# A change to a kernel

A Trainium2 kernel in raw Bass. Each change is traced through the code before it is run; then its result is given, and at the end why.

## The inputs

From the reference program:

~~~python
D_MODEL = 1024
BATCH = 1
SEQ = 256
DEPTH = 2
DEC_BATCH = 8
DEC_SEQ = 1
PAST_LEN = 2048
PAGE_SIZE = 128
N_BRANCH = 4
BRANCH_W = D_MODEL // N_BRANCH
RWKV_N = 64
RWKV_H = BRANCH_W // RWKV_N
RWKV_W_LORA = 32
RWKV_A_LORA = 32
RWKV_G_LORA = 64
RWKV_COLS = 3 * BRANCH_W + RWKV_W_LORA + RWKV_A_LORA + RWKV_G_LORA
RWKV_GN_EPS = 64e-5
ML_DH = 64
ML_H = BRANCH_W // ML_DH
ML_CONV = 4
GLA_H = 4
GLA_DV = BRANCH_W // GLA_H
GLA_DK = GLA_DV // 2
GLA_LORA = 16
GLA_TAU = 16.0
RG_BLOCKS = 4
RG_BW = BRANCH_W // RG_BLOCKS
RG_CONV = 4
RG_C = 8.0
CHUNK = 64
D_FF = 2816
N_EXPERTS = 8
TOP_K = 2
N_DENSE = (DEPTH + 1) // 2
N_MOE = DEPTH // 2
DN_ALPHA = (2 * DEPTH) ** 0.25
DN_BETA = (8 * DEPTH) ** -0.25
LN_EPS = 1e-5
IN_SIZES = (
    RWKV_COLS,
    2 * BRANCH_W,
    BRANCH_W,
    BRANCH_W,
    ML_H,
    ML_H,
    GLA_H * GLA_DK,
    GLA_H * GLA_DK,
    BRANCH_W,
    BRANCH_W,
    GLA_LORA,
    BRANCH_W,
    BRANCH_W,
    N_BRANCH * D_MODEL,
)
~~~

The reference program's inputs, by name, type and shape:

~~~text
x_prompt: float32 [1, 256, 1024]
x_sample: float32 [8, 1, 1024]
state_rwkv_shift: float32 [2, 8, 896]
state_rwkv_S: float32 [2, 8, 4, 64, 64]
state_mlstm_conv: float32 [2, 8, 3, 512]
state_mlstm_C: float32 [2, 8, 4, 64, 64]
state_mlstm_n: float32 [2, 8, 4, 64]
state_mlstm_m: float32 [2, 8, 4]
state_gla_S: float32 [2, 8, 4, 32, 64]
state_rglru_conv: float32 [2, 8, 3, 256]
state_rglru_h: float32 [2, 8, 256]
w_in: float32 [2, 1024, 7320]
b_in: float32 [2, 7320]
rwkv_mu: float32 [2, 896]
rwkv_w0: float32 [2, 256]
rwkv_w_up: float32 [2, 32, 256]
rwkv_a0: float32 [2, 256]
rwkv_a_up: float32 [2, 32, 256]
rwkv_g_up: float32 [2, 64, 256]
rwkv_k_k: float32 [2, 256]
rwkv_k_a: float32 [2, 256]
rwkv_r_k: float32 [2, 4, 64]
rwkv_ln_w: float32 [2, 256]
rwkv_ln_b: float32 [2, 256]
mlstm_conv_w: float32 [2, 4, 512]
mlstm_conv_b: float32 [2, 512]
mlstm_norm_w: float32 [2, 256]
gla_alpha_up: float32 [2, 16, 128]
gla_alpha_b: float32 [2, 128]
gla_norm_w: float32 [2, 256]
rglru_conv_w: float32 [2, 4, 256]
rglru_conv_b: float32 [2, 256]
rglru_wa: float32 [2, 4, 64, 64]
rglru_ba: float32 [2, 256]
rglru_wx: float32 [2, 4, 64, 64]
rglru_bx: float32 [2, 256]
rglru_lambda: float32 [2, 256]
w_branch: float32 [2, 4, 256, 1024]
w_out: float32 [2, 1024, 1024]
ln1_g: float32 [2, 1024]
ln1_b: float32 [2, 1024]
ffn_wg: float32 [1, 1024, 2816]
ffn_wu: float32 [1, 1024, 2816]
ffn_wd: float32 [1, 2816, 1024]
moe_router: float32 [1, 1024, 8]
moe_router_b: float32 [1, 8]
moe_wg: float32 [1, 8, 1024, 2816]
moe_wu: float32 [1, 8, 1024, 2816]
moe_wd: float32 [1, 8, 2816, 1024]
ln2_g: float32 [2, 1024]
ln2_b: float32 [2, 1024]
~~~

## The kernel

This version passes the check below. Parts that the changes do not touch are left out, as marked.

~~~python
from contextlib import ExitStack
import numpy as np
import concourse.bass as bass
from concourse import mybir
F32 = mybir.dt.float32
F32R = mybir.dt.float32r
I32 = mybir.dt.int32
U32 = mybir.dt.uint32
ALU = mybir.AluOpType
ACT = mybir.ActivationFunctionType
AX_X = mybir.AxisListType.X
P = 128
D = 1024
KT = D // P
DEPTH = 2
TP, TD = 256, 8
T = TP + TD
FF = 2816
NE = 8
CH = 64
NC = TP // CH
ALPHA = (2 * DEPTH) ** 0.25
LN_EPS = 1e-5
TR, TK, TV, TLO, TMI, TMQ, TMK, TMV, TGQ, TGK, TMO, TGV, TGG, TRX, TRY = 0, 2, 4, 6, 7, 8, 10, 12, 14, 15, 16, 18, 20, 22, 24
NU = 26
NG = 32
NM = NU + NG
# ... lines 28 to 31 left out
GR = 8
RG, ML, GL, RW = 3, 1, 2, 0
FC = FF // 256
FT = FF // P
# ... lines 36 to 49 left out
    at, = (gate for gate, name in TAILS.items() if name == tail)
# ... lines 51 to 96 left out
HI_SLOT = [0, 1, 2, 3] * 7 + [0, 1, 2] * 2 + [0, 1, 2, 3] * 8
# ... lines 98 to 102 left out
    at = 0
# ... lines 104 to 110 left out
NPAR = _cols()
# ... lines 112 to 118 stand in the diff
        at += n
    return at
NCON = _const_cols()
def constants():
# ... lines 123 to 125 left out
    def put(name, m):
        c[:m.shape[0], CC[name]:CC[name] + m.shape[1]] = m
    b64, b16 = s // 64 == t // 64, s // 16 == t // 16
    put("ident", np.eye(P))
    put("bo", b64 * 1.0)
# ... lines 131 to 136 stand in the diff
    put("mlo", -1.0 * (b64 & ~b16 & (t < s)))
    put("i64", 1.0 * (i[:, None] % 64 == np.arange(64)[None]))
    put("neg", np.where(s <= t, 0.0, -1e30))
# ... lines 140 to 142 left out
    put("reset", np.tile(1.0 * (np.arange(TP) % CH != 0), (P, 1)))
    put("ones", np.ones((P, TP)))
    put("tri", 1.0 * (s < t))
    put("iota", np.tile(np.arange(P), (P, 1)))
    return c
class Steps:
    def __init__(self, nc, ctx, engine, table):
        self.engine = engine
        self.first, self.count, self.sem, self.fired, self.seen = {}, {}, {}, {}, {}
        for name, n in table:
            g = self.group(name, n)
            if g not in self.sem:
                self.sem[g] = ctx.enter_context(nc.semaphore(f"{g}_{engine}"))
# ... lines 156 to 161 left out
    def step(self, name, i=0):
        if RECORD:
            self.seen[name] = self.seen.get(name, 0) + 1
            return self.scratch, 1
        g, first = self.first[name]
        assert self.fired[g] % self.count[g] == first + i, (self.engine, name, i, self.fired[g], self.count[g], first)
        self.fired[g] += 1
        return self.sem[g], 1
    def at(self, name, l, i=0):
        if RECORD:
            return self.scratch, 1
        g, first = self.first[name]
        return self.sem[g], l * self.count[g] + first + i + 1
RECORD = False
PE_TABLE = (
# ... lines 177 to 180 left out
    ("gt.dy", 1), ("n2.var", 1), ("rw.wa", 1), ("rw.g", 1), ("rw.ksum", 1),
    ("rw.bonus", 1), ("rd.dsa", 1), ("rd.dy", 1), ("rw.turn", 1), ("rw.bk", 2),
# ... lines 183 to 189 stand in the diff
    ("rg.sqrt", 1), ("ml.silu", 1), ("ml.exps", 1), ("ml.og", 1), ("gate.tile", 32),
    ("ml.d", 4), ("ml.abs", 1), ("n1.sq", 1), ("n1.sqrt", 1), ("gl.og", 1),
# ... lines 192 to 199 stand in the diff
    ("rg.var", 1), ("rg.out", 1), ("ml.conv", 1), ("ml.rows", 1), ("ml.qk", 1),
    ("ml.dec_rows", 1), ("ml.gcol", 1), ("mg.up", 32), ("ml.sd", 4), ("ml.kw", 4),
# ... lines 202 to 204 left out
    ("rw.mixed", 1), ("gt.kv", 1), ("gt.dec", 1), ("gt.dq", 1), ("gt.dy", 1), ("n2.centred", 1),
    ("n2.var", 1), ("gt.branch", 1), ("rw.sg", 1), ("rw.rk", 1), ("rw.ksum", 1),
    ("rw.bonus", 1), ("rw.cum", 1), ("rw.ops", 1), ("rd.dx", 1), ("rd.sa", 1), ("rd.vk", 1), ("rd.dec", 1), ("rd.dr", 1),
# ... lines 208 to 215 stand in the diff
def mid(ap, n):
    return ap.unsqueeze(1).broadcast_to([ap.shape[0], n, ap.shape[1]])
def program(nc, A, O):
    with ExitStack() as ctx:
        where, end = {}, [SBUF_FIRST]
        def sb(name, shape, dt=F32, at=None):
# ... lines 222 to 225 left out
        def sem(name):
            return ctx.enter_context(nc.semaphore(name))
        pe_of = Steps(nc, ctx, "pe", PE_TABLE)
        act_of = Steps(nc, ctx, "act", ACT_TABLE)
        dve_of = Steps(nc, ctx, "dve", DVE_TABLE)
# ... lines 231 to 233 left out
        act_link, dve_link, tail_link = sem("act_link"), sem("dve_link"), sem("tail_link")
        hi_done, lo_done, x_hi, x_lo = sem("hi_done"), sem("lo_done"), sem("x_hi"), sem("x_lo")
        const_in, router_in, x_in = sem("const_in"), sem("router_in"), sem("x_in")
        par_in, layer_in = sem("par_in"), sem("layer_in")
        ml_state_in, gl_state_in, rw_state_in = sem("ml_state_in"), sem("gl_state_in"), sem("rw_state_in")
        state_out, decoded_out = sem("state_out"), sem("decoded_out")
        slot_in = [sem(f"slot_in{i}") for i in range(XSLOTS)]
        logits_done, rows_turned, rows_hi, rows_lo = sem("logits_done"), sem("rows_turned"), sem("rows_hi"), sem("rows_lo")
        top_known, top_exp, masked, ranked = sem("top_known"), sem("top_exp"), sem("masked"), sem("ranked")
        rounds_known, rows_begun = sem("rounds_known"), sem("rows_begun")
        placed, place_ready, placeT_pe, placeT_ready = sem("placed"), sem("place_ready"), sem("placeT_pe"), sem("placeT_ready")
        rows_gathered, rows_kept = sem("rows_gathered"), sem("rows_kept")
        gathered, gather_kept, gather_split = sem("gathered"), sem("gather_kept"), sem("gather_split")
# ... lines 247 to 252 stand in the diff
        con = sb("con", [P, NCON])
        par = sb("par", [P, NPAR])
        half = sb("half", [P, NPAR])
# ... lines 256 to 258 left out
        X = sb("X", [P, KT, T])
        V8 = sb("V8", [P, KT, T])
        small = sb("small", [P, 612])
        count_i = sb("count_i", [1, 4], I32)
        SQ8 = sb("SQ8", [P, KT, T])
        BIG = sb("BIG", [P, (NU + GR + KT) * T])
# ... lines 265 to 271 left out
        WH = sb("WH", [P, AHEAD, SLOT], F32R, at=where["BIG"])
# ... lines 273 to 291 left out
        MG = BIG[:, (NU + GR) * T:(NU + GR + KT) * T].rearrange("p (n t) -> p n t", t=T)
        mA = ctx.enter_context(nc.psum_tensor("mA", [P, 4, 512], F32))
        mW = ctx.enter_context(nc.psum_tensor("mW", [P, 4, 512], F32))
# ... lines 295 to 301 stand in the diff
            return pc(name, i, lo, hi, half)
# ... lines 303 to 320 left out
        n0 = sm(2, TD)
# ... lines 322 to 327 left out
        lam4 = sm(2)
# ... lines 329 to 405 left out
        YE = ar(D)
        PGT = ar(2, T)
# ... lines 408 to 411 left out
        class Weight:
# ... lines 413 to 428 left out
            def lo(self, half):
                return lo_done, 2 * self.split + half + 1
# ... lines 431 to 442 left out
        of_pair, of_up, of_out, of_ffn = {}, {}, {}, []
        for l in range(DEPTH):
            for n, item in enumerate(PAIRS):
                if item[0] == "u":
                    source, user = A["w_in"][l, item[1] // 2], pe_of.at("u.tile", l, 2 * n + 1)
                else:
                    _, g, q = item
# ... lines 450 to 463 left out
        def halves_of(ap, half):
            return ap[:, SLOT // 2 * half:SLOT // 2 * half + SLOT // 2]
        def landed(m, j):
            k = j % XSLOTS
# ... lines 468 to 473 stand in the diff
            eng.wait_ge(rounds_known, 1)
            return eng.value_load(count_i[0:1, 0:1], min_val=NE // 2 - 1, max_val=3 * (NE // 2) - 1)
        @block.sync
        def _(sp):
            sp.dma_start(X[:, :, :], A["x"]).then_inc(x_in, 16)
            for i, w in enumerate(weights):
                if w.freed:
                    sp.wait_ge(*w.freed)
                sp.dma_start(w.raw, w.source).then_inc(slot_in[w.slot], 16)
                if i == 1:
                    sp.dma_start(con[:, :], A["const"]).then_inc(const_in, 16)
            def load_expert(m, row, j):
                sp.wait_ge(*used(m, j - XSLOTS))
                if j in (XSLOTS, PAIR):
                    sp.sem_inc(rows_begun, 1)
                sp.dma_start(expert_slot(j), A["moe"][bass.ds(row + ROW[j % PAIR], 1), :, :].rearrange("a p n -> (a p) n"))\
                    .then_inc(slot_in[j % XSLOTS], 16)
            sp.wait_ge(decoded_out, 16 * DECODED * DEPTH)
            for j in range(XSLOTS):
                load_expert(0, 0, j)
            tail = last_pair(sp)
# ... lines 495 to 497 left out
                    load_expert(m, rows[j // PAIR], j)
# ... lines 499 to 515 stand in the diff
                    pool.dma_start(dst, A[src][l]).then_inc(layer_in, 16)
# ... lines 517 to 528 left out
        numbers, emptied = {}, []
# ... lines 530 to 536 left out
        for l in range(DEPTH):
            tiles = gates = ups = 0
# ... lines 539 to 559 left out
        def pair_of(kind, l, i=0):
# ... lines 561 to 563 left out
        def acc(kind, l, i):
            return mA[:, numbers[kind, l, i] % 4, 0:T]
        def ff_acc(c, i):
            return (mW, mA)[c % 2][:, i, 0:T]
        def filler(work, table):
            def fill(point):
                for _ in range(table.get(point, 0)):
                    next(work)
                if point == "rest":
# ... lines 573 to 578 stand in the diff
                act.wait_ge(*used(m, hi_user_before(j)))
                nact.activation(WH[:, HI_SLOT[j % PAIR], :], expert_slot(j), ACT.Copy).then_inc(weights_hi, 1)
            def keep_rows(n, part):
                act.wait_ge(rows_gathered, 2 * n + (part + 1))
                nact.activation(YE[:, 512 * part:512 * part + 512], mW[:, 3 - part, :], ACT.Copy).then_inc(rows_kept, 1)
# ... lines 584 to 599 left out
            tail = last_pair(act)
# ... lines 601 to 605 left out
            def experts(m, last):
                for u in range(2):
# ... lines 608 to 643 left out
                    nact.activation(YE, WF[:, 0:1024], ACT.Copy).then_inc(down_kept, 1)
# ... lines 645 to 650 left out
        def _(act):
            nact = nc.scalar
            linked = [0]
            def link(ins):
                linked[0] += 1
                ins.then_inc(act_link, 1)
# ... lines 657 to 662 stand in the diff
            act.wait_ge(x_in, 16)
            for half in range(2):
                round_x(half)
            for l in range(DEPTH):
                act.wait_ge(par_in, 16 * (l + 1))
                if l:
                    act.wait_ge(state_out, 16 * STORES * l)
                    act.wait_ge(decoded_out, 16 * DECODED * l)
                act.wait_ge(*dve_of.at("u.half", l))
                def squares(name, tiles):
                    act.wait_ge(*dve_of.at(f"{name}.centred", l))
                    nact.activation(OT[:, tiles, :], OO[:, tiles, :], ACT.Square).then_inc(*act_of.step(f"{name}.sq"))
# ... lines 675 to 679 left out
                def tail(gate):
# ... lines 681 to 699 left out
                def streamed():
                    u = gate = split = 0
                    for n, item in enumerate(PAIRS):
# ... lines 703 to 711 left out
                        for q in range(2):
# ... lines 713 to 717 left out
                            else:
# ... lines 719 to 721 left out
                                nact.activation(GT[:, gate % GR, :], acc("gate", l, gate), ACT.Tanh, scale=0.5,
                                                bias=hc("bgate", KT * item[1] + 2 * item[2] + q))\
# ... lines 724 to 844 left out
                store(O["rS"][l], SS[:, :, NC, :])
# ... lines 846 to 869 stand in the diff
                    w = of_ffn[i]
# ... lines 871 to 873 left out
                    nact.activation(w.rounded, w.raw, ACT.Copy).then_inc(hi_done, 2)
                if l == 0:
                    act.wait_ge(*dve_of.at("rw.branch", l))
# ... lines 877 to 895 left out
        def moe_vector(dve, v, link, linked):
            MUL, ADD, SUB, MAX, EQ = ALU.mult, ALU.add, ALU.subtract, ALU.max, ALU.is_equal
# ... lines 898 to 965 left out
            tail = last_pair(dve)
# ... lines 967 to 969 left out
                    ins = v.tensor_scalar(PL[:, i, :], C("iota"), RANK[:, i, bass.ds(n, 1)], None, EQ)
# ... lines 971 to 975 left out
# ... lines 976 to 984 stand in the diff
                                XEH[:, u, 4 * part:4 * part + 4, :].bitcast(F32), SUB).then_inc(gather_split, 1)
# ... lines 986 to 994 left out
            dve.sem_inc(scatter_added, 1)
# ... lines 996 to 1035 left out
            with dve.Fori(0, tail) as m:
                experts(m, False)
# ... lines 1038 to 1044 stand in the diff
            v = nc.vector
            linked = [0, 0]
            def link(ins):
                linked[0] += 1
                links[0] += 1
                own = linked[0]
                ins.then_inc(dve_link, 1)
                between[0](f"link{links[0]}")
                dve.wait_ge(dve_link, own)
            def done(ins, name, i=0):
                ins.then_inc(*dve_of.step(name, i))
                dve.wait_ge(*dve_of.at(name, layer[0], i))
            layer, links, between = [0], [0], [None]
            MUL, ADD, SUB, MAX = ALU.mult, ALU.add, ALU.subtract, ALU.max
# ... lines 1059 to 1188 left out
            def streamed():
                l, up, n, behind = layer[0], 0, 0, []
                for item in STREAM:
# ... lines 1192 to 1210 left out
                    _, g, q2 = item
# ... lines 1212 to 1228 left out
            def head_norm(fill, name, tiles, eps):
                l = layer[0]
                fill(f"{name}.mean")
                dve.wait_ge(*pe_of.at(f"{name}.mean", l))
                done(v.tensor_tensor(OO[:, tiles, :], OO[:, tiles, :], mW[:, 0:2, 0:T], SUB), f"{name}.centred")
                fill(f"{name}.var")
                dve.wait_ge(*pe_of.at(f"{name}.var", l))
                done(v.tensor_scalar(OT[:, tiles, :], mW[:, 2:4, 0:T], eps, None, ADD), f"{name}.var")
                fill(f"{name}.sqrt")
                dve.wait_ge(*act_of.at(f"{name}.sqrt", l))
                link(v.reciprocal(OT[:, tiles, :], OT[:, tiles, :]))
# ... lines 1240 to 1246 stand in the diff
                fill = filler(streamed(), DVE_FILL)
                links[0], between[0] = 0, fill
# ... lines 1249 to 1260 stand in the diff
                dve.wait_ge(*act_of.at("u.tile", l, 1))
# ... lines 1262 to 1314 left out
                v.tensor_tensor_scan(row(0), C("ones", TP, 4), f[:, 0:TP], 0.0, MUL, ADD)
# ... lines 1316 to 1488 left out
                    v.tensor_tensor(QT, NB[:, :, 0:P], mid(C("ident"), 4), ADD)
# ... lines 1490 to 1528 left out
                done(v.tensor_tensor(rr, OO[:, 0:2, :], GG, MUL), "rw.branch")
                fill("rest")
                def split_ffn(i):
# ... lines 1532 to 1560 stand in the diff
                        for q in range(2):
                            ins = v.scalar_tensor_tensor(FTH[:, c % 2, q, :], FTH[:, c % 2, q, :], 1.0,
                                                         ff_acc(c, q), ADD, MUL)
                        link(ins)
                        dve.wait_ge(*pe_of.at("ff.part", l, 2 * c + 1))
# ... lines 1566 to 1568 left out
                        tiles = slice(2 * c, 2 * c + 2)
                        link(v.tensor_copy(HH[:, tiles, :], HF[:, c % 2, :, :]))
                        v.tensor_tensor(HL[:, tiles, :], HF[:, c % 2, :, :], HH[:, tiles, :].bitcast(F32), SUB)\
                            .then_inc(*dve_of.step("ff.hl", c))
                        split_ffn(2 * c + 3)
                    split_ffn(2 * FC + 2)
                    for p in range(4):
# ... lines 1576 to 1595 stand in the diff
                n = P if i < 2 else TD
# ... lines 1597 to 1603 left out
            ones = C("ones", P)
# ... lines 1605 to 1613 left out
            tail = last_pair(pe)
# ... lines 1615 to 1618 left out
                    ins = nc.tensor.transpose(mW[:, 2, P * i:P * i + m], PG[0:m, i, :], C("ident", m, m))
# ... lines 1620 to 1633 left out
                    ins = nc.tensor.transpose(mW[:, 3 - part, P * k:P * k + P], YE[:, f:f + P], C("ident"))
                ins.then_inc(gathered, 1)
            def scatter(n, i, placed):
                pe.wait_ge(scatter_added, n * 4 + (i // 2 + 1))
                for q in range(2):
                    mm(mW[:, 2 + q, 0:T], YE[:, P * (i + q):P * (i + q) + P], placed).then_inc(scattered, 1)
# ... lines 1640 to 1646 left out
            def experts(m, last):
                for u in range(2):
# ... lines 1649 to 1654 left out
                            ins = nc.tensor.transpose(mA[:, 2 + b, P * q:P * q + P], HT[:, b, P * q:P * q + P], C("ident"))
                        ins.then_inc(hidden_turned, 1)
                    def down(c):
# ... lines 1658 to 1662 left out
                        wh, wl = WH[:, HI_SLOT[j], :], expert_low(j)
# ... lines 1664 to 1669 left out
                    def gate_up(c, part):
# ... lines 1671 to 1674 left out
                        wh, wl = WH[:, HI_SLOT[j], :], expert_low(j)
# ... lines 1676 to 1704 left out
            with pe.Fori(tail, tail + 1) as m:
# ... lines 1706 to 1716 stand in the diff
                return nc.tensor.matmul(out, w, x, start=start, stop=stop, skip_group_check=True)
            def turn(out, x, n=P):
                return nc.tensor.transpose(out, x, C("ident", n, n))
            def free(n):
                if n >= 4:
                    pe.wait_ge(*emptied[n - 4])
# ... lines 1723 to 1730 stand in the diff
                    yield
            def split_tile(kind, l, i, w, q, name):
                free(numbers[kind, l, i])
                wh, wl = (x.rearrange("p (k n) -> p k n", k=KT)[:, :, P * q:P * q + P] for x in (w.rounded, w.low))
                for k in range(KT):
                    if q == 0 and k % 4 == 0:
                        pe.wait_ge(*w.lo(k // 4))
# ... lines 1738 to 1742 left out
            def plain_pair(kind, name, l, i0, w, x):
                pe.wait_ge(*w.landed)
# ... lines 1745 to 1762 stand in the diff
                        return mA[:, numbers[name, l, k] % 4, :]
# ... lines 1764 to 1819 left out
                def streamed():
                    n = up = 0
                    for item in STREAM:
                        if item[0] in ("u", "gate"):
                            w = of_pair[l, n]
                            kind, i0 = ("u", 2 * n) if item[0] == "u" else ("gate", 2 * n - NU)
                            if n < PLAIN:
# ... lines 1827 to 1833 stand in the diff
                            continue
                        if item[0] == "tail":
                            yield from tail_of(item[1])
                            continue
                        _, g, q2 = item
                        w = of_up[l, g]
                        if q2 == 0:
                            pe.wait_ge(*w.landed)
                            pe.wait_ge(*dve_of.at({RG: "rg.out", ML: "mt.branch", GL: "gt.branch", RW: "rw.branch"}[g], l))
# ... lines 1843 to 2101 left out
                head_norm("n0", (0, 1))
# ... lines 2103 to 2131 stand in the diff
                            i = 2 * c + part
                            pe.wait_ge(*of_ffn[i].lo(1))
# ... lines 2134 to 2141 stand in the diff
                            ins.then_inc(*pe_of.step("ff.part", i))
                    pe.wait_ge(*dve_of.at("ff.hid", l, FC - 2))
                    for p in range(4):
                        for w in range(3):
                            i = 2 * FC + 3 * p + w
                            pe.wait_ge(*of_ffn[i].lo(1))
                            tiles = range(KT * w, min(KT * w + KT, FT))
                            pe.wait_ge(*dve_of.at("ff.hl", l, tiles[-1] // 2))
                            wh, wl = (x.rearrange("p (k n) -> p k n", k=KT) for x in (of_ffn[i].rounded, of_ffn[i].low))
                            for q in range(2):
                                if w == 0:
                                    free(numbers["d", l, 2 * p + q])
                                for k in tiles:
                                    for a, x in ((wh, HH), (wh, HL), (wl, HH)):
                                        ins = mm(acc("d", l, 2 * p + q), a[:, k % KT, P * q:P * q + P], x[:, k, :],
                                                 k == 0 and a is wh and x is HH, k == FT - 1 and a is wl)
                                if w == 2:
# ... lines 2159 to 2172 stand in the diff
    off = np.concatenate([[0], np.cumsum(IN_SIZES)])
    rw, mqk, mv, mo, mi, mf, gq, gk, gv, gg, ga, rx, ry, gates = off[:14]
# ... lines 2175 to 2194 left out
def lay_out(i):
    f = {k: np.asarray(x) for k, x in i.items()}
    L = DEPTH
# ... lines 2198 to 2205 left out
    bias = np.zeros((L, NM * P), np.float32)
# ... lines 2207 to 2211 left out
    down = np.zeros((3 * KT * P, D), np.float32)
# ... lines 2213 to 2254 left out
OUTS = {"y": (P, KT, T), "h": (DEPTH, P, 2, 9), "rconv": (DEPTH, P, 2, 3, 9), "shift": (DEPTH, P, 7, 9), "m": (DEPTH, 4, 9),
# ... lines 2256 to 2275 left out
    return tuple(np.ascontiguousarray(a) for a in out)
# ... lines 2277 to 2282 left out
    O = {k: nc.dram_tensor(f"out_{k}_dram", shape, F32, kind="ExternalOutput").ap() for k, shape in OUTS.items()}
# ... lines 2284 to 2286 left out
~~~

## The check

Each version is built for the chip and then run in the instruction-level simulator with its race detector on. The run must end, and the outputs must be finite and agree with the reference within bounds. A version can fail by a data race, a semaphore race, a deadlock, NaN or inf, wrong values, a read of memory that it has not written, or a refusal by the build. The simulator fills memory that was never written with NaN and refuses most reads of bytes that still belong to an earlier tile. The race detector takes semaphore waits and drains, with what follows from them, as order. Queue order serves between TensorE's matmuls and transposes, except in the row-tile case below; on another engine it does not order a compute instruction's write after an earlier compute instruction's read, whatever the distance. It also counts as data races, when nothing orders them, two engines on one PSUM bank and 32-partition quadrant, reads included; two matmuls from different row tiles of one tiling mode into one bank and quadrant; and two Pool instructions in which different Q7 cores both read or both write the same 16 partitions, the cores being counted from each operand's start partition. A wait on an engine's compute instruction covers its earlier compute instructions. Most reads of SBUF or PSUM bytes last written under another tensor's name are refused, padding included.

## Change 1, to the kernel above

~~~diff
--- before.py
+++ after.py
@@ -112,7 +112,7 @@
 CC = {}
 def _const_cols():
     at = 0
-    for name, n in (("ident", P), ("mean", 1), ("ones", TP), ("tri", P), ("iota", P), ("eps", 1),
+    for name, n in (("ident", P), ("mean", 1), ("mean4", 1), ("ones", TP), ("tri", P), ("iota", P), ("eps", 1),
                     ("bo", P), ("bom", P), ("mb", 256), ("mk", 256), ("ml16", P), ("mlo", P),
                     ("i64", 64), ("neg", P), ("gv", 256), ("gy", 256), ("gm", 256), ("reset", TP)):
         CC[name] = at
@@ -131,6 +131,7 @@
     put("bom", b64 / 64.0)
     put("eps", np.full((P, 1), 4 * LN_EPS))
     put("mean", np.full((P, 1), 1.0 / D))
+    put("mean4", np.full((P, 1), 2.0 / D))
     put("mb", np.concatenate([-1.0 * (b16 & (s < t)), -1.0 * (b64 & (s <= t))], 1))
     put("mk", np.concatenate([1.0 * (b64 & (s < t)), 1.0 * (b64 & (s <= t))], 1))
     put("ml16", -1.0 * (b16 & (t < s)))
@@ -183,7 +184,7 @@
     ("rw.l", 2), ("rw.p2", 2), ("rw.p4", 2), ("rw.p8", 2), ("rw.q", 2),
     ("rw.et", 2), ("rw.e", 6), ("rw.wt", 2), ("rw.z", 4), ("rw.s", 4),
     ("rw.y", 2), ("n0.mean", 1), ("n0.var", 1), ("mg.out", 8), ("ln.mean", 2),
-    ("ln.var", 2), ("ff.part", 30), ("ff.down", 8),
+    ("ln.delta", 2), ("ln.var", 2), ("ff.part", 30), ("ff.down", 8),
 )
 ACT_TABLE = (
     ("u.tile", 26), ("rg.tanh", 1), ("lg.exp", 1), ("rg.exp", 1), ("rg.gelu", 1),
@@ -192,8 +193,8 @@
     ("gl.exp", 1), ("n2.sq", 1), ("n2.sqrt", 1), ("rw.lora", 1), ("rw.ksq", 1),
     ("rw.wa", 1), ("rw.g", 1), ("rw.ksqrt", 1), ("rw.exp", 1), ("rw.p2", 2),
     ("rw.p4", 2), ("rw.p8", 2), ("rw.et", 2), ("rw.wt", 2), ("n0.sq", 1),
-    ("n0.sqrt", 1), ("ln.sq", 4), ("ln.sqrt", 2), ("ln.half", 2),
-    ("ln.norm", 2), ("ff.tanh", 11),
+    ("n0.sqrt", 1), ("ln.sq", 8), ("ln.dsq", 2), ("ln.sqrt", 2), ("ln.x", 6),
+    ("ff.tanh", 11),
 )
 DVE_TABLE = (
     ("u.half", 1), ("lg.in", 1), ("rg.conv", 1), ("rg.loga", 1), ("rg.gelu_in", 1),
@@ -208,8 +209,8 @@
     ("rd.dy", 1), ("rd.dout", 1), ("rw.turned", 1), ("rw.bk", 2), ("rw.l", 2),
     ("rw.q0", 2), ("rw.q1", 2), ("rw.q2", 2), ("rw.v0", 2), ("rw.e", 6),
     ("rw.z", 4), ("rw.state", 4), ("rw.y", 2), ("n0.centred", 1), ("n0.var", 1),
-    ("rw.branch", 1), ("ms.sum", 4), ("mg.out", 8), ("ln.centred", 4),
-    ("ln.scaled", 4), ("ff.hid", 11), ("ff.hl", 11), ("ff.down", 8),
+    ("rw.branch", 1), ("ms.sum", 4), ("mg.out", 8), ("ln.sum", 2), ("ln.shifted", 2), ("ln.centred", 2),
+    ("ln.squares", 2), ("ln.var", 2), ("ln.scaled", 8), ("ln.x", 2), ("ff.hid", 11), ("ff.hl", 11), ("ff.down", 8),
 )
 def col(ap, n):
     return ap.unsqueeze(2).broadcast_to([ap.shape[0], ap.shape[1], n])
@@ -247,6 +248,7 @@
         weights_used, weights_hi, weights_lo = sem("weights_used"), sem("weights_hi"), sem("weights_lo")
         tanh_done, gated, hidden = sem("tanh_done"), sem("gated"), sem("hidden")
         hidden_turned, turned_hi, turned_lo = sem("hidden_turned"), sem("turned_hi"), sem("turned_lo")
+        last_centred = sem("last_centred")
         down_kept, scattered, scatter_added = sem("down_kept"), sem("scattered"), sem("scatter_added")
         XH, XL = sb("XH", [P, KT, T], F32R), sb("XL", [P, KT, T], F32R)
         slots = sb("slots", [P, SLOTS, SLOT])
@@ -295,7 +297,7 @@
         WF = mW[:, :, :].rearrange("p a b -> p (a b)")
         def C(name, n=P, rows=P):
             return con[0:rows, CC[name]:CC[name] + n]
-        mean_of = C("mean", 1).broadcast_to([P, P])
+        mean_of, mean_of_half = (C(name, 1).broadcast_to([P, P]) for name in ("mean", "mean4"))
         def pc(name, i=0, lo=0, hi=P, src=par):
             return src[lo:hi, PC[name] + i:PC[name] + i + 1]
         def hc(name, i=0, lo=0, hi=P):
@@ -468,6 +470,10 @@
             return slot_in[k], (m * (PAIR // XSLOTS) + (uses0[k] + j // XSLOTS + 1)) * 16
         def used(m, j):
             return weights_used, m * PAIR + (j + 1 + XSLOTS)
+        def x_ready(l, i, p):
+            return act_of.at("ln.x", l, 3 * i + p) if p < 3 else dve_of.at("ln.x", l, i)
+        def shift_bank(l, i):
+            return mA[:, numbers["out", 0, 4] % 4, 0:T] if l == i == 0 else mW[:, 0, 0:T]
         block = ctx.enter_context(nc.Block())
         STORES, DECODED = 7, 5
         def last_pair(eng):
@@ -499,17 +505,17 @@
             with sp.Fori(tail, tail + 1) as m:
                 for j in range(XSLOTS, PAIR):
                     load_expert(m, (NE // 2 - 1) * PAIR, j)
-            sp.wait_ge(*act_of.at("ln.half", 1, 1))
-            sp.dma_start(O["y"][:, 0:4, :], X[:, 0:4, :]).then_inc(state_out, 16)
-            sp.wait_ge(*act_of.at("ln.norm", 1, 1))
-            sp.dma_start(O["y"][:, 4:8, :], X[:, 4:8, :]).then_inc(state_out, 16)
-            sp.wait_ge(state_out, 16 * (STORES * DEPTH + 2))
+            for p in range(4):
+                sp.wait_ge(*x_ready(1, 1, p))
+                sp.dma_start(O["y"][:, 2 * p:2 * p + 2, :], X[:, 2 * p:2 * p + 2, :]).then_inc(state_out, 16)
+            sp.wait_ge(state_out, 16 * (STORES * DEPTH + 4))
             sp.wait_ge(decoded_out, 16 * DECODED * DEPTH)
         @block.gpsimd
         def _(pool):
             for l in range(DEPTH):
                 if l:
-                    pool.wait_ge(*act_of.at("ln.norm", l - 1, 1))
+                    for p in (2, 3):
+                        pool.wait_ge(*x_ready(l - 1, 1, p))
                 pool.dma_start(par[:, :], A["par"][l]).then_inc(par_in, 16)
                 for dst, src in ((lora[:, :], "lora"), (alup[:, :], "alup"), (rgw[:, :, :], "rgw"), (shift_in, "shift"),
                                  (mbuf, "mconv"), (rbuf, "rconv"), (h0, "h0"), (n0, "n0"), (m0, "m0")):
@@ -573,6 +579,7 @@
                     for _ in work:
                         pass
             return fill
+        LAST_BANKS = mW[:, 2:4, 0:T], mA[:, 0:2, 0:T], mA[:, 2:4, 0:T], mW[:, 2:4, 0:T]
         def moe_scalar(act, nact):
             def round_weights(m, j):
                 act.wait_ge(*landed(m, j))
@@ -657,6 +664,8 @@
                 act.wait_ge(act_link, linked[0])
             def store(dst, src):
                 act.dma_start(dst, src).then_inc(state_out, 16)
+            SQUARES = (slice(0, 4), slice(4, 6), slice(6, 7), slice(7, 8))
+            LAST_SQUARES = tuple(slice(2 * p, 2 * p + 2) for p in range(4))
             def round_x(half):
                 tiles = slice(4 * half, 4 * half + 4)
                 nact.activation(XH[:, tiles, :], X[:, tiles, :], ACT.Copy).then_inc(x_hi, 1)
@@ -846,24 +855,35 @@
                 head_norm("n0", slice(0, 2))
                 fill("rest")
                 def norm(i):
-                    for h in range(2):
-                        act.wait_ge(*dve_of.at("ln.centred", l, 2 * i + h))
-                        nact.activation(V8[:, 4 * h:4 * h + 4, :], SQ8[:, 4 * h:4 * h + 4, :], ACT.Square)\
-                            .then_inc(*act_of.step("ln.sq", 2 * i + h))
-                    act.wait_ge(*pe_of.at("ln.var", l, i))
-                    nact.activation(V8[:, 1, :], mW[:, 1, 0:T], ACT.Sqrt, bias=C("eps", 1)).then_inc(*act_of.step("ln.sqrt", i))
-                    for j in range(KT):
-                        if j % 4 == 0:
-                            act.wait_ge(*dve_of.at("ln.scaled", l, 2 * i + j // 4))
-                        ins = nact.activation(X[:, j, :], SQ8[:, j, :], ACT.Identity, scale=pc(f"ln{i + 1}g", j),
-                                              bias=pc(f"ln{i + 1}b", j))
-                        if j % 4 == 3:
-                            ins.then_inc(*act_of.step(("ln.half", "ln.norm")[j // 4], i))
-                            if l == i == 0:
-                                act.wait_ge(*act_of.at(("ln.half", "ln.norm")[j // 4], l, i))
-                                round_x(j // 4)
+                    nact.activation(lam4[:, 0:1], C("eps", 1), ACT.Sqrt)
+                    for n, tiles in enumerate(LAST_SQUARES if l and i else SQUARES):
+                        if l and i:
+                            act.wait_ge(last_centred, n + 1)
+                        elif n == 0:
+                            act.wait_ge(*dve_of.at("ln.centred", l, i))
+                        else:
+                            act.wait_ge(*dve_of.at(("mg.out", "ff.down")[i], l, n + 4))
+                        nact.activation(V8[:, tiles, :], SQ8[:, tiles, :], ACT.Square).then_inc(*act_of.step("ln.sq", 4 * i + n))
+                    if l and i:
+                        act.wait_ge(*pe_of.at("ln.var", l, i))
+                        nact.activation(V8[:, 3, :], mW[:, 1, 0:T], ACT.Sqrt, bias=C("eps", 1)).then_inc(*act_of.step("ln.sqrt", i))
+                    else:
+                        act.wait_ge(*pe_of.at("ln.delta", l, i))
+                        nact.activation(V8[:, 2, :], shift_bank(l, i), ACT.Square).then_inc(*act_of.step("ln.dsq", i))
+                        act.wait_ge(*dve_of.at("ln.var", l, i))
+                        nact.activation(V8[:, 3, :], V8[:, 3, :], ACT.Sqrt, bias=C("eps", 1)).then_inc(*act_of.step("ln.sqrt", i))
+                    for p in range(4 if l == i == 0 else 3):
+                        act.wait_ge(*dve_of.at("ln.scaled", l, 4 * i + p))
+                        for j in (2 * p, 2 * p + 1):
+                            ins = nact.activation((XH if l == i == 0 else X)[:, j, :], SQ8[:, j, :], ACT.Identity,
+                                                  scale=pc(f"ln{i + 1}g", j), bias=pc(f"ln{i + 1}b", j))
+                        if p < 3:
+                            ins.then_inc(*act_of.step("ln.x", 3 * i + p))
+                        else:
+                            ins.then_inc(x_hi, 1)
                     if l == 0 and i == 1:
-                        act.wait_ge(*act_of.at("ln.norm", l, i))
+                        for p in range(4):
+                            act.wait_ge(*x_ready(l, i, p))
                         for half in range(2):
                             round_x(half)
                 def round_ffn(i):
@@ -976,9 +996,9 @@
             def turned(n, u):
                 dve.wait_ge(placeT_pe, n + 1)
                 v.tensor_copy(PGT[:, u, :], mW[:, 2, 0:T]).then_inc(placeT_ready, 1)
-            def add(n, i):
+            def add(n, i, bank=mW[:, 2:4, 0:T]):
                 dve.wait_ge(scattered, n * KT + (i + 2))
-                v.tensor_tensor(SQ8[:, i:i + 2, :], SQ8[:, i:i + 2, :], mW[:, 2:4, 0:T], ADD).then_inc(scatter_added, 1)
+                v.tensor_tensor(SQ8[:, i:i + 2, :], SQ8[:, i:i + 2, :], bank, ADD).then_inc(scatter_added, 1)
             def split_tokens(n, u, part):
                 dve.wait_ge(gather_kept, 2 * n + (part + 1))
                 v.tensor_tensor(XEL[:, u, 4 * part:4 * part + 4, :], mW[:, 3 - part, :].rearrange("p (k n) -> p k n", k=4),
@@ -1038,7 +1058,10 @@
             with dve.Fori(tail, tail + 1) as m:
                 experts(m, True)
             for i in range(0, KT, 2):
-                add(tail * 2 + 2, i)
+                add(tail * 2 + 2, i, LAST_BANKS[i // 2])
+                if i == 2:
+                    dve.wait_ge(scatter_added, tail * 8 + 11)
+                    v.tensor_tensor(V8[:, 0:2, :], SQ8[:, 0:2, :], SQ8[:, 2:4, :], ADD).then_inc(*dve_of.step("ln.sum", 1))
             dve.wait_ge(scatter_added, tail * 8 + 13)
         @block.vector
         def _(dve):
@@ -1240,7 +1263,7 @@
                 link(v.tensor_tensor(OO[:, tiles, :], OO[:, tiles, :], OT[:, tiles, :], MUL))
             def split_x(n, h):
                 tiles = slice(4 * h, 4 * h + 4)
-                dve.wait_ge(x_hi, 2 * n + h + 1)
+                dve.wait_ge(x_hi, 3 * n + h + 1)
                 v.tensor_tensor(XL[:, tiles, :], X[:, tiles, :], XH[:, tiles, :].bitcast(F32), SUB).then_inc(x_lo, 1)
             for l in range(DEPTH):
                 layer[0] = l
@@ -1249,12 +1272,12 @@
                 dve.wait_ge(par_in, 16 * (l + 1))
                 done(v.tensor_scalar(half[:, :], par[:, :], 0.5, None, MUL), "u.half")
                 for h in range(2):
-                    split_x(2 * l, h)
+                    split_x(l, h)
                 fill("loads9")
                 dve.wait_ge(*loads(l, 9))
                 dve.wait_ge(const_in, 16)
                 if l:
-                    dve.wait_ge(*act_of.at("ln.norm", l - 1, 1))
+                    dve.wait_ge(*act_of.at("ln.x", l - 1, 5))
                 link(v.memset(LG[:, T:2 * T], 0.0))
                 v.tensor_copy(LG[:, 2 * T:2 * T + 2], par[:, PC["lam"]:PC["lam"] + 2])
                 fill("u.tile1")
@@ -1532,29 +1555,89 @@
                     w = of_ffn[i]
                     dve.wait_ge(*w.hi(1))
                     v.tensor_tensor(w.low, w.raw, w.rounded.bitcast(F32), SUB).then_inc(lo_done, 2)
+                def finish(n, i, kind, name):
+                    halves = [slice(0, 4), slice(4, 8)]
+                    if i == 4:
+                        dve.wait_ge(*pe_of.at("ln.mean", l, n))
+                        v.tensor_tensor(SQ8[:, halves[0], :], SQ8[:, halves[0], :], mid(mW[:, 0, 0:T], 4), SUB)\
+                            .then_inc(*dve_of.step("ln.centred", n))
+                        done(v.scalar_tensor_tensor(SQ8[:, halves[1], :], X[:, halves[1], :], 2 * ALPHA, mid(mW[:, 0, 0:T], 4),
+                                                    MUL, SUB), "ln.shifted", n)
+                    dve.wait_ge(*pe_of.at(name, l, i))
+                    if i < 4:
+                        done(v.scalar_tensor_tensor(SQ8[:, i, :], X[:, i, :], 2 * ALPHA, acc(kind, l, i), MUL, ADD), name, i)
+                    else:
+                        done(v.tensor_tensor(SQ8[:, i, :], SQ8[:, i, :], acc(kind, l, i), ADD), name, i)
+                    if i in (1, 2):
+                        link(v.tensor_tensor(V8[:, 0, :], V8[:, 0, :] if i == 2 else SQ8[:, 0, :], SQ8[:, i, :], ADD))
+                    if i == 3:
+                        v.tensor_tensor(V8[:, 0, :], V8[:, 0, :], SQ8[:, i, :], ADD).then_inc(*dve_of.step("ln.sum", n))
+                    if i == 4:
+                        dve.wait_ge(*act_of.at("ln.sq", l, 4 * n))
+                        link(v.tensor_tensor(V8[:, 0:2, :], V8[:, 0:2, :], V8[:, 2:4, :], ADD))
+                        link(v.tensor_tensor(V8[:, 0, :], V8[:, 0, :], V8[:, 1, :], ADD))
+                    if i == 5:
+                        link(v.tensor_tensor(V8[:, 1, :], SQ8[:, 4, :], SQ8[:, 5, :], ADD))
+                        dve.wait_ge(*act_of.at("ln.sq", l, 4 * n + 1))
+                        link(v.tensor_tensor(V8[:, 4, :], V8[:, 4, :], V8[:, 5, :], ADD))
+                        link(v.tensor_tensor(V8[:, 0, :], V8[:, 0, :], V8[:, 4, :], ADD))
+                    if i == 6:
+                        v.tensor_tensor(V8[:, 1, :], V8[:, 1, :], SQ8[:, 6, :], ADD)
+                        dve.wait_ge(*act_of.at("ln.sq", l, 4 * n + 2))
+                        v.tensor_tensor(V8[:, 0, :], V8[:, 0, :], V8[:, 6, :], ADD).then_inc(*dve_of.step("ln.squares", n))
                 for i in range(KT):
-                    dve.wait_ge(*pe_of.at("mg.out", l, i))
-                    done(v.scalar_tensor_tensor(SQ8[:, i, :], X[:, i, :], 2 * ALPHA, acc("out", l, i), MUL, ADD), "mg.out", i)
+                    finish(0, i, "out", "mg.out")
                     if l == 0 and i in (1, 3):
                         split_ffn(i // 2)
                 def norm(i):
-                    halves = [slice(0, 4), slice(4, 8)]
-                    dve.wait_ge(*pe_of.at("ln.mean", l, i))
-                    for h in range(2):
-                        v.tensor_tensor(SQ8[:, halves[h], :], SQ8[:, halves[h], :], mid(mW[:, 0, 0:T], 4), SUB)\
-                            .then_inc(*dve_of.step("ln.centred", 2 * i + h))
-                    dve.wait_ge(*dve_of.at("ln.centred", l, 2 * i + 1))
+                    pairs = [slice(2 * p, 2 * p + 2) for p in range(4)]
+                    def centre(p):
+                        return v.tensor_tensor(SQ8[:, pairs[p], :], SQ8[:, pairs[p], :], mid(shift_bank(l, i), 2), SUB)
+                    def scale(p):
+                        v.tensor_tensor(SQ8[:, pairs[p], :], SQ8[:, pairs[p], :], mid(V8[:, 3, :], 2), MUL)\
+                            .then_inc(*dve_of.step("ln.scaled", 4 * i + p))
+                    def shape(p):
+                        for j in (2 * p, 2 * p + 1):
+                            ins = v.tensor_scalar(X[:, j, :], SQ8[:, j, :], pc(f"ln{i + 1}g", j), pc(f"ln{i + 1}b", j), MUL, ADD)
+                        return ins
+                    if l and i:
+                        dve.wait_ge(*pe_of.at("ln.mean", l, i))
+                        for p in range(4):
+                            centre(p).then_inc(last_centred, 1)
+                        dve.wait_ge(last_centred, 4)
+                    else:
+                        dve.wait_ge(*pe_of.at("ln.delta", l, i))
+                        dve.wait_ge(*act_of.at("ln.dsq", l, i))
+                        dve.wait_ge(*pe_of.at("ln.var", l, i))
+                        v.tensor_tensor(V8[:, 3, :], mW[:, 1, 0:T], V8[:, 2, :], SUB).then_inc(*dve_of.step("ln.var", i))
+                        centre(0)
+                        link(centre(1))
                     dve.wait_ge(*act_of.at("ln.sqrt", l, i))
-                    link(v.reciprocal(V8[:, 1, :], V8[:, 1, :]))
-                    for h in range(2):
-                        v.tensor_tensor(SQ8[:, halves[h], :], SQ8[:, halves[h], :], mid(V8[:, 1, :], 4), MUL)\
-                            .then_inc(*dve_of.step("ln.scaled", 2 * i + h))
-                    if l or i:
-                        dve.wait_ge(*act_of.at("ln.norm", l, i))
+                    link(v.reciprocal(V8[:, 3, :], V8[:, 3, :]))
+                    scale(0)
+                    scale(1)
+                    if l == i == 0:
+                        dve.wait_ge(*dve_of.at("ln.scaled", l, 1))
+                        for p in range(4):
+                            if p < 2:
+                                link(centre(2 + p))
+                            link(shape(p)) if p < 3 else done(shape(p), "ln.x", i)
+                            dve.wait_ge(*(act_of.at("ln.x", l, p) if p < 3 else (x_hi, 3)))
+                            v.tensor_tensor(XL[:, pairs[p], :], X[:, pairs[p], :], XH[:, pairs[p], :].bitcast(F32), SUB)\
+                                .then_inc(x_lo, 1)
+                            if p < 2:
+                                scale(2 + p)
+                                dve.wait_ge(*dve_of.at("ln.scaled", l, 2 + p))
+                        return
+                    for p in (2, 3):
+                        if not (l and i):
+                            link(centre(p))
+                        scale(p)
+                    dve.wait_ge(*dve_of.at("ln.scaled", l, 4 * i + 3))
+                    done(shape(3), "ln.x", i)
+                    dve.wait_ge(*act_of.at("ln.x", l, 3 * i + 2))
                 norm(0)
                 if l == 0:
-                    for h in range(2):
-                        split_x(1, h)
                     for c in range(FC):
                         split_ffn(2 * c + 2)
                         dve.wait_ge(*act_of.at("ff.tanh", l, c))
@@ -1576,20 +1659,20 @@
                         if p < 3:
                             split_ffn(2 * FC + 3 * p + 3)
                         for i in range(2 * p, 2 * p + 2):
-                            dve.wait_ge(*pe_of.at("ff.down", l, i))
-                            done(v.scalar_tensor_tensor(SQ8[:, i, :], X[:, i, :], 2 * ALPHA, acc("d", l, i), MUL, ADD),
-                                 "ff.down", i)
+                            finish(1, i, "d", "ff.down")
                         if p < 3:
                             split_ffn(2 * FC + 3 * p + 4)
                             split_ffn(2 * FC + 3 * p + 5)
                 else:
                     moe_vector(dve, v, link, linked)
                 norm(1)
-        def moe_tensor(pe, mm, mean):
+        def moe_tensor(pe, mm):
             pe.wait_ge(router_in, 32)
             for i in range(3):
                 n = P if i < 2 else TD
                 for k in range(KT):
+                    if i == 0 and k % 2 == 0:
+                        pe.wait_ge(*x_ready(1, 0, k // 2))
                     ins = mm(mA[0:n, 0, NE * i:NE * i + NE], X[:, k, P * i:P * i + n], router[:, k, :], k == 0, k == KT - 1)
             ins.then_inc(logits_done, 1)
             def turn_rows_of_x(i):
@@ -1706,11 +1789,18 @@
                 experts(m, True)
             pe.wait_ge(down_kept, tail * 2 + 3)
             for i in range(0, KT, 2):
-                scatter(tail * 2 + 2, i, PGT[:, 1, :])
-                if i:
-                    mean(1, i - 2)
-            pe.wait_ge(scatter_added, tail * 8 + 13)
-            mean(1, KT - 2)
+                if i in (0, 6):
+                    pe.wait_ge(scatter_added, tail * 8 + (9 if i == 0 else 10))
+                for q in range(2):
+                    mm(LAST_BANKS[i // 2][:, q, :], YE[:, P * (i + q):P * (i + q) + P], PGT[:, 1, :]).then_inc(scattered, 1)
+            pe.wait_ge(*dve_of.at("ln.sum", 1, 1))
+            for k in (0, 1):
+                mm(mW[:, 0, 0:T], mean_of, V8[:, k, :], k == 0, False)
+            for k in range(4, KT):
+                if k % 2 == 0:
+                    pe.wait_ge(scatter_added, tail * 8 + (12 if k == 4 else 13))
+                ins = mm(mW[:, 0, 0:T], mean_of, SQ8[:, k, :], False, k == KT - 1)
+            ins.then_inc(*pe_of.step("ln.mean", 1))
         @block.tensor
         def _(pe):
             def mm(out, w, x, start=True, stop=True):
@@ -1723,8 +1813,8 @@
             def tile(kind, l, i, w, x, name):
                 free(numbers[kind, l, i])
                 for k, (wk, xk) in enumerate(zip(w, x)):
-                    if k == 4 and rest_of_x:
-                        pe.wait_ge(*rest_of_x.pop())
+                    if k % 2 == 0 and x_pairs:
+                        pe.wait_ge(*x_pairs.pop(0))
                     ins = mm(acc(kind, l, i), wk, xk, k == 0, k == len(w) - 1)
                     if k == len(w) - 1:
                         ins.then_inc(*pe_of.step(name, i))
@@ -1745,18 +1835,16 @@
                 wt = w.raw.rearrange("p (k n) -> p k n", k=KT)
                 for q in range(2):
                     yield from tile(kind, l, i0 + q, [wt[:, k, P * q:P * q + P] for k in range(KT)], x, name)
-            rest_of_x = []
+            x_pairs = []
             bo = C("bo")
             pe.wait_ge(x_in, 16)
             for l in range(DEPTH):
                 xs = [X[:, k, :] for k in range(KT)]
                 if l:
-                    pe.wait_ge(*act_of.at("ln.half", l - 1, 1))
-                def mean(i, k0):
-                    for k in (k0, k0 + 1):
-                        ins = mm(mW[:, 0, 0:T], mean_of, SQ8[:, k, :], k == 0, k == KT - 1)
-                    if k == KT - 1:
-                        ins.then_inc(*pe_of.step("ln.mean", i))
+                    x_pairs[:] = [x_ready(l - 1, 1, p) for p in range(4)]
+                def mean_of_first(n):
+                    pe.wait_ge(*dve_of.at("ln.sum", l, n))
+                    mm(mW[:, 0, 0:T], mean_of_half, V8[:, 0, :]).then_inc(*pe_of.step("ln.mean", n))
                 def tail_of(name):
                     def into(k):
                         free(numbers[name, l, k])
@@ -1827,7 +1915,7 @@
                                 yield from plain_pair(kind, f"{kind}.tile", l, i0, w, xs)
                             else:
                                 if n == PLAIN:
-                                    pe.wait_ge(x_lo, 4 * l + 2)
+                                    pe.wait_ge(x_lo, 6 * l + 2)
                                 for q in range(2):
                                     yield from split_tile(kind, l, i0 + q, w, q, f"{kind}.tile")
                             n += 1
@@ -2103,29 +2191,45 @@
                 fill("rest")
                 pe.wait_ge(*dve_of.at("ms.sum", l, 3))
                 for p in range(4):
-                    for _ in plain_pair("out", "mg.out", l, 2 * p, of_out[l, p], [MG[:, k, :] for k in range(KT)]):
-                        pass
-                    if p:
-                        pe.wait_ge(*dve_of.at("mg.out", l, 2 * p - 1))
-                        mean(0, 2 * p - 2)
+                    for n, _ in enumerate(plain_pair("out", "mg.out", l, 2 * p, of_out[l, p], [MG[:, k, :] for k in range(KT)])):
+                        if p == 2 and n == KT - 1:
+                            mean_of_first(0)
                 def norm(i):
-                    for k in range(KT):
-                        if k % 4 == 0:
-                            pe.wait_ge(*act_of.at("ln.sq", l, 2 * i + k // 4))
-                        ins = mm(mW[:, 1, 0:T], mean_of, V8[:, k, :], k == 0, k == KT - 1)
-                    ins.then_inc(*pe_of.step("ln.var", i))
-                    pe.wait_ge(*act_of.at("ln.half", l, i))
-                    rest_of_x.append(act_of.at("ln.norm", l, i))
+                    if l and i:
+                        for p in range(4):
+                            pe.wait_ge(*act_of.at("ln.sq", l, 4 * i + p))
+                            for k in (2 * p, 2 * p + 1):
+                                ins = mm(mW[:, 1, 0:T], mean_of, V8[:, k, :], k == 0, k == KT - 1)
+                                if k == 0:
+                                    ins.then_inc(*pe_of.step("ln.delta", i))
+                        ins.then_inc(*pe_of.step("ln.var", i))
+                        return
+                    pe.wait_ge(*dve_of.at("ln.squares", l, i))
+                    mm(shift_bank(l, i), mean_of, V8[:, 1, :], True, False)
+                    pe.wait_ge(*dve_of.at(("mg.out", "ff.down")[i], l, KT - 1))
+                    mm(shift_bank(l, i), mean_of, SQ8[:, 7, :], False, True).then_inc(*pe_of.step("ln.delta", i))
+                    mm(mW[:, 1, 0:T], mean_of, V8[:, 0, :], True, False)
+                    pe.wait_ge(*act_of.at("ln.sq", l, 4 * i + 3))
+                    mm(mW[:, 1, 0:T], mean_of, V8[:, 7, :], False, True).then_inc(*pe_of.step("ln.var", i))
                 if l == DEPTH - 1:
                     pe.wait_ge(*pe_of.at("mg.out", l, KT - 1))
                     pe.sem_inc(weights_used, XSLOTS)
-                pe.wait_ge(*dve_of.at("mg.out", l, KT - 1))
-                mean(0, KT - 2)
                 norm(0)
                 if l == 0:
-                    rest_of_x[:] = [(x_lo, 4)]
-                    pe.wait_ge(x_lo, 3)
-                    for c in range(FC):
+                    for p in range(4):
+                        pe.wait_ge(x_lo, p + 3)
+                        for part in range(2):
+                            pe.wait_ge(*of_ffn[part].lo(1))
+                            wh, wl = (w.rearrange("p (k n) -> p k n", k=KT) for w in (of_ffn[part].rounded, of_ffn[part].low))
+                            for q in range(2):
+                                for k in (2 * p, 2 * p + 1):
+                                    for w, x in ((wh, XH), (wh, XL), (wl, XH)):
+                                        ins = mm(ff_acc(0, 2 * part + q), w[:, k, P * q:P * q + P], x[:, k, :],
+                                                 k == 0 and w is wh and x is XH, k == KT - 1 and w is wl)
+                            if p == 3:
+                                ins.then_inc(*pe_of.step("ff.part", part))
+                    pe.wait_ge(*dve_of.at("ln.x", l, 0))
+                    for c in range(1, FC):
                         if c >= 2:
                             pe.wait_ge(*dve_of.at("ff.hid", l, c - 2))
                         for part in range(2):
@@ -2134,8 +2238,6 @@
                             wh, wl = (w.rearrange("p (k n) -> p k n", k=KT) for w in (of_ffn[i].rounded, of_ffn[i].low))
                             for q in range(2):
                                 for k in range(KT):
-                                    if k == 4 and rest_of_x:
-                                        pe.wait_ge(*rest_of_x.pop())
                                     for w, x in ((wh, XH), (wh, XL), (wl, XH)):
                                         ins = mm(ff_acc(c, 2 * part + q), w[:, k, P * q:P * q + P], x[:, k, :],
                                                  k == 0 and w is wh and x is XH, k == KT - 1 and w is wl)
@@ -2159,14 +2261,10 @@
                                     ins.then_inc(*pe_of.step("ff.down", 2 * p + q))
                             if w < 2:
                                 ins.then_inc(*pe_of.step("ff.part", i - p))
-                        if p:
-                            pe.wait_ge(*dve_of.at("ff.down", l, 2 * p - 1))
-                            mean(1, 2 * p - 2)
-                    pe.wait_ge(*dve_of.at("ff.down", l, KT - 1))
-                    mean(1, KT - 2)
+                            if (p, w) == (2, 0):
+                                mean_of_first(1)
                 else:
-                    pe.wait_ge(*rest_of_x.pop())
-                    moe_tensor(pe, mm, mean)
+                    moe_tensor(pe, mm)
                 norm(1)
 IN_SIZES = (896, 512, 256, 256, 4, 4, 128, 128, 256, 256, 16, 256, 256, 4096)
 def projection_columns():
~~~

### Trace

**1. The hunks in order.**
- Constants: column `mean4` (2/D).
- Tables: `ln.delta`, `ln.dsq`, `ln.x`, `ln.sum`, `ln.shifted`, `ln.squares`, `ln.var`; new counts for `ln.sq`, `ln.centred`, `ln.scaled`.
- Semaphore `last_centred`; helpers `mean_of_half`, `x_ready`, `shift_bank`.
- SP stores `y` in four pairs; Pool waits for pairs 2 and 3.
- `LAST_BANKS` spreads the last scatter over mW 2:4, mA 0:2, mA 2:4, mW 2:4.
- ACT: a dummy Sqrt into `lam4`, squares by pieces, XH written directly in the first norm.
- DVE: `add` takes a bank, `ln.sum` is formed, `split_x` counts change, `finish` and `norm` are new.
- PE: logits wait by pairs, final mean, `x_pairs`, `mean_of_first`, `norm`, first FFN chunk by pairs.

**2. Arithmetic.** `V8[:, 0]` holds SQ8 tiles 0+1+2+3 (i=1, 2, 3). Times 2/1024 that is m, the mean of the first 512 rows. Tiles 0..3 become y−m, and tiles 4..7 start as 2αX−m and gain `acc`. The first half then sums to zero, so delta = (4+5+6 in `V8[:, 1]`, plus `SQ8[:, 7]`)/D is the mean of y−m. For the squares, i=4 folds 0..3, i=5 adds 4 and 5, i=6 adds 6, and PE adds `V8[:, 7]`. Var = E − delta², eps is added in the Sqrt, and `centre` subtracts delta. The values are right.

**3. `finish` hazards.** Could centring overwrite SQ8[3] while the `ln.sum` add reads it? DVE waits for `ln.mean`, and PE issues that only after `ln.sum`; closed. ACT overwrites `V8[:, 0:4]` after `ln.centred`, which follows PE's read of V8[0]. At i=4 DVE waits for `ln.sq` 4n, and both folds are linked. At i=5, V8[1] is rewritten after its linked reader. At i=6 the first add is unlinked, but it and the second write different tiles, and `ln.squares` on the second covers it for PE. `ln.shifted` is waited on before tile 4 is added to.

**4. mW[0] and the shift bank.** In layer 0's norm 0, delta goes to the mA bank of out 4. Outs 5, 6, 7 have the next three numbers, hence other banks, and out 4 was emptied before `ln.squares`. So PE may write there while DVE reads out 7. Elsewhere delta overwrites mW[0], whose readers at i=4 precede `ln.squares`. ACT reads the bank for `ln.dsq`; DVE waits for `ln.dsq` before `centre`, so the two readers do not collide. The Trainium skill's PSUM page makes even two reads of one bank and quadrant a collision, so this wait is needed and present. Var uses mW[1], another bank.

**5. Deadlock in the out projection?** PE calls `mean_of_first(0)` at n=7 of p=2, the end of tile 4. It waits for `ln.sum`, which needs tile 3, already signalled. DVE's finish(4) then waits for `ln.mean` and for ACT's first square. ACT needs only `ln.centred`, given that its rounds of FFN weights 0 and 1 precede norm(0); that order is among left-out lines, but DVE's splits 0 and 1 stood before `ln.centred` in the old code too. PE can do tiles 6 and 7 meanwhile: `free` needs tiles 2 and 3.

**6. Deadlock in the down projection?** At p=2, DVE stops in finish(1, 4) until ACT squares tiles 0..3, while splits 2·FC+10 and +11 are outstanding. ACT, if it rounds everything first, must reach +11. DVE has split through +9 (p=2 does `2 * FC + 3 * p + 3`). PE can therefore run +6, +7, +8 and +9, since d 6 and 7 need only d 2 and 3 emptied. It signals `ff.part` for +6 before `mean_of_first(1)`. With at least two rounded slots ACT gets through +11. The ring size is in left-out lines; nothing printed closes a cycle.

**7. Counts.** x_hi: 2 at start, 3 from norm 0 of layer 0, then 4 and 5 from `round_x`. `3 * n + h + 1` gives 1, 2, then 4, 5. x_lo: 2, then 3..6, then 7, 8; PE waits for 2, 3..6 (`p + 3`) and `6 * l + 2` = 8. `ln.x` on ACT steps 3i+p, six per layer; on DVE two. `ln.dsq`, `ln.centred`, `ln.squares`, `ln.var` (DVE) skip only the last norm of the last layer, so earlier `at` values hold: `ln.dsq` at (1,0) is 3 after three steps. state_out ends at 16·(14+4).

**8. First norm, XH and X.** For p=0 DVE centres pair 2, shapes X pair 0, waits for ACT's `ln.x` 0, subtracts, then scales pair 2. For p=2, shape reads pair 2 after `ln.scaled` 2. For p=3 it waits for x_hi 3. X from DVE and XH from ACT may round differently, but XL = X − XH takes up the difference. PE's x_lo wait implies XH too. Earlier PE readers of XH are behind `ln.delta`, on which ACT waits.

**9. First FFN chunk.** It writes mW 0..3 as four groups in four banks, so interleaving clears no group's bits. mW[1]'s reader `ln.var` precedes x_lo 3. Chunk 1 uses mA, where `centre(2)` and `centre(3)` still read; `pe.wait_ge(*dve_of.at("ln.x", l, 0))` stands before it. Closed.

**10. Last scatter.** With N = 2·tail+2, scatter_added is 8·tail+9 before it. i=0 waits for 9; i=6 reuses mW 2:4 and waits for 10, the first add. mA 0:2 and 2:4 held gate/up results and hidden transposes, which have to be read before the down products exist; `down_kept` is waited on first. DVE waits for scattered N·8+i+2. After add 2 the count is +11, as waited, and `V8[:, 0:2]` gives tiles 0+2 and 1+3. PE adds tiles 4, 5 after +12 and 6, 7 after +13. mW[0] was copied by ACT before `down_kept`.

**11. Does V8[0:2], written here earlier than before, overlap YE or PGT, which PE still reads?** The base of `ar` is left out. V8 is its own `sb` allocation, and no printed line places `ar` in it.

**12. Last norm.** Four `centre`s reach last_centred 4. ACT squares pair n after n+1, PE accumulates all eight, and ACT writes V8[3] only after `ln.var`, behind PE's read. DVE scales only after `ln.sqrt`, which follows all squares.

**13. Layer boundary.** `x_pairs` gives its four waits at k=0, 2, 4, 6 of the first tile. Pair 3 is DVE's `ln.x`, after every `centre` read of mW[0]. Pool rewrites `par` after ACT's last `ln.x` and DVE's `ln.x`, covering both readers. Router logits wait for each pair at i=0.

**14. `lam4`.** ACT writes column 0 after `head_norm("n0")`, whose DVE waits put the recurrent gate's readers behind it. The next layer has to form it again from a new `par`, though those lines are left out. The input is `eps`, positive, so no NaN.

**15. Weighing.** No printed line fails. The riskiest new access is the delta write into a live accumulation region, closed by `ln.squares` and, for later mA use, by `ln.x`. What remains open is in left-out lines: ring sizes, the grouping of steps and the base of `ar`. The forecast is a pass.

Verdict before the run: it passes the check (chance of passing: 82 in 100).

### Result

The version passed the check. It also gave the right result on a Trainium2 chip.

## Why change 1 passed

A near version failed with a data race:

~~~text
RaceCondition: Single-core race (core 0)
READ(X_58) without proper synchronization with prior op WRITE(X_58) which is DVE instruction #416, but this READ is only synchronized with DVE instructions through #415.
Prior Instruction I-4463 : DVE TensorScalarPtr wait:S[dve_link]>=62 out=[dt.float32@X_58_set:[[2112, 128], [1, 264]]] in=[dt.float32@SQ8_62_set:[[2112, 128], [1, 264]], dt.float32@par_53_set+120:[[152, 128], [1, 1]], dt.float32@par_53_set+128:[[152, 128], [1, 1]]] op0=AluOpType.mult reverse0=False op1=AluOpType.add reverse1=False apply_transpose=False is_tensor_scalar_addr=False is_scalar_tensor_tensor=False is_tensor_tensor_scan=False negate_second_output=False 
[cut]
~~~

From that version to this one:

~~~diff
--- before.py
+++ after.py
@@ -856,6 +856,5 @@
                 fill("rest")
                 def norm(i):
-                    if l and i:
-                        nact.activation(lam4[:, 0:1], C("eps", 1), ACT.Sqrt)
+                    nact.activation(lam4[:, 0:1], C("eps", 1), ACT.Sqrt)
                     for n, tiles in enumerate(LAST_SQUARES if l and i else SQUARES):
                         if l and i:
@@ -879,6 +878,4 @@
                             ins = nact.activation((XH if l == i == 0 else X)[:, j, :], SQ8[:, j, :], ACT.Identity,
                                                   scale=pc(f"ln{i + 1}g", j), bias=pc(f"ln{i + 1}b", j))
-                            if l == i == 0 and j % 2 == 0:
-                                ins.then_inc(x_hi, 1)
                         if p < 3:
                             ins.then_inc(*act_of.step("ln.x", 3 * i + p))
@@ -1625,5 +1622,5 @@
                             if p < 2:
                                 link(centre(2 + p))
-                            shape(p) if p < 3 else done(shape(p), "ln.x", i)
+                            link(shape(p)) if p < 3 else done(shape(p), "ln.x", i)
                             dve.wait_ge(*(act_of.at("ln.x", l, p) if p < 3 else (x_hi, 3)))
                             v.tensor_tensor(XL[:, pairs[p], :], X[:, pairs[p], :], XH[:, pairs[p], :].bitcast(F32), SUB)\
~~~

The easiest place to break is the first norm of layer 0. There DVE writes `X` in `shape(p)` and its next instruction reads the same pair into `XL`. The wait between them, `act_of.at("ln.x", l, p)`, covers ACT's write of `XH`. ACT's chain reaches DVE only through `ln.scaled`, earlier than `shape(p)`, so it says nothing of DVE's own write of `X`. What orders that is `link(shape(p)) if p < 3 else done(shape(p), "ln.x", i)`: the second instruction of the pair raises `dve_link`, DVE waits, and that wait covers the first one too.

The near version had a bare `shape(p)` for p < 3. Its message names the writer I-4463, a multiply-add into tile 0 of `X` from `SQ8` and two `par` columns, issued after `dve_link` >= 62. This is `shape(0)` with j = 0, following `link(centre(2))`. The reader is cut off; likely it is the `XL` subtraction, ordered only through DVE #415 while the write is #416.

The deciding rule, that only waits and drains order a Vector read after a Vector write, comes from the check's statement and the message. The Trainium skill's VectorE page also measures stale same-engine reads on trn2. The other pieces hold by `ln.squares`, `ln.dsq` and `ln.x`, as traced.

The trace in hindsight. The forecast was right. Step 8 walked the deciding loop but said only "shapes X pair 0, waits for ACT's `ln.x` 0, subtracts"; it never asked what orders DVE's write of `X` before DVE's read, so the `link` that holds the case went unnamed. Step 15 is false in "the delta write into a live accumulation region": the bank of out 4 had been emptied, as step 4 says, and other norms use `mW[:, 0, 0:T]` after its readers. The recounted numbers in steps 6, 7 and 10 stand. The result settles, for the simulator and the one chip run, the doubts left to unseen lines: rounding order (5), ring size (6), reads of mA before the down products (10), the base of `ar` (11), `lam4` (14) and the grouping of steps (15).

To carry over. When a change makes a Vector instruction read what the preceding Vector instruction wrote, look for a wait that covers that write or a drain between the two; a wait on ACT for the other operand does not cover it unless ACT had waited for that write, directly or through another engine.
